# A change to a kernel

A Trainium2 kernel in raw Bass. Each change is traced through the code before it is run; then its result is given, and at the end why.

## The inputs

From the reference program:

~~~python
D_MODEL = 1024
BATCH = 1
SEQ = 512
DEPTH = 1
DEC_BATCH = 8
DEC_SEQ = 1
PAST_LEN = 2048
PAGE_SIZE = 128
HEAD_DIM = D_MODEL // 16
NSA_HEADS = 8
NSA_KV_HEADS = 2
NSA_GROUP = NSA_HEADS // NSA_KV_HEADS
MLSTM_HEADS = 4
POOL_GROUPS = 4
NSA_W = NSA_HEADS * HEAD_DIM
KV_W = NSA_KV_HEADS * HEAD_DIM
MLSTM_W = MLSTM_HEADS * HEAD_DIM
POOL_W = POOL_GROUPS * HEAD_DIM
MIX_W = NSA_W + MLSTM_W + POOL_W
IN_SPLITS = (NSA_W, 6 * KV_W, 3 * NSA_HEADS, 3 * MLSTM_W, 2 * MLSTM_HEADS, MLSTM_W, POOL_W)
IN_W = NSA_W + 6 * KV_W + 3 * NSA_HEADS + 3 * MLSTM_W + 2 * MLSTM_HEADS + MLSTM_W + POOL_W
CMP_STRIDE = 16
CMP_LEN = 2 * CMP_STRIDE
SLC_BLOCK = 64
SLC_RATIO = SLC_BLOCK // CMP_STRIDE
N_SEL = 16
WINDOW = 512
Q_BLOCK = 128
MLSTM_CHUNK = 64
POOL_WINDOWS = (2, 4, 8, 16)
POOL_STATE = 15
D_FF = 2816
FFN_CONV = 3
RMS_EPS = 1e-6
NEG = -1e30
FORCE = 1e6
kernel_name = 'hybrid_nsa_mlstm_pool_decoder_step'
~~~

The reference program's inputs, by name, type and shape:

~~~text
x_prompt: float32 [1, 512, 1024]
x_sample: float32 [8, 1, 1024]
cache_k: float32 [1, 160, 128, 2, 2, 64]
cache_v: float32 [1, 160, 128, 2, 2, 64]
cache_win_k: float32 [1, 8, 512, 2, 64]
cache_win_v: float32 [1, 8, 512, 2, 64]
state_mlstm_C: float32 [1, 8, 4, 64, 64]
state_mlstm_n: float32 [1, 8, 4, 64]
state_mlstm_m: float32 [1, 8, 4]
state_pool: float32 [1, 8, 15, 256]
state_ffn_conv: float32 [1, 8, 2, 5632]
page_table: int32 [8, 16]
c_prompt: float32 [1, 1024]
c_sample: float32 [8, 1024]
norm1_g: float32 [1, 1024]
norm2_g: float32 [1, 1024]
ada_w: float32 [1, 1024, 6144]
ada_b: float32 [1, 6144]
w_in: float32 [1, 1024, 2592]
nsa_cmp_pos: float32 [1, 2, 32, 64]
nsa_cmp_w: float32 [1, 2, 64, 64]
nsa_cmp_b: float32 [1, 2, 64]
mlstm_gate_b: float32 [1, 8]
pool_w: float32 [1, 4, 64, 64]
pool_scale: float32 [1, 256]
w_out: float32 [1, 1024, 1024]
ffn_w_up: float32 [1, 1024, 5632]
ffn_conv_w: float32 [1, 3, 5632]
ffn_conv_b: float32 [1, 5632]
ffn_w_down: float32 [1, 2816, 1024]
final_g: float32 [1024]
~~~

## The kernel

This version passes the check below. Parts that the changes do not touch are left out, as marked.

~~~python
from contextlib import ExitStack
import numpy as np
import concourse.bass as bass
from concourse import mybir
F32 = mybir.dt.float32
F32R = mybir.dt.float32r
I32 = mybir.dt.int32
ALU = mybir.AluOpType
ACT = mybir.ActivationFunctionType
AX = mybir.AxisListType.X
P = 128
D = 1024
KD = D // P
S = 512
NB = 8
T = S + NB
# ... lines 17 to 32 left out
EPS = 1e-6
(T_Q, T_KC, T_VC, T_KS, T_KW, T_MK, T_MQ, T_MO, T_PU, T_G, T_VS, T_VW, T_MV) = (0, 4, 5, 6, 7, 8, 10, 12, 14, 16, 17, 18, 19)
N_IN = 21
# ... lines 36 to 42 stand in the diff
def _layout(parts):
    at, out = 0, {}
    for name, n in parts:
# ... lines 46 to 48 left out
PAR, NPAR = _layout([("g1", 8), ("g2", 8), ("gf", 8), ("ada_b", 48), ("conv_w", 132), ("conv_b", 44), ("pool_s", 2),
                     ("wpos", 64), ("bk", 1), ("gate_b", 1), ("igb", 1), ("fgb", 1), ("c", 72),
                     ("cw", 256), ("bv", 128), ("pw", 256), ("mn", 64), ("mm", 1)])
CON, NCON = _layout([("ident", 128), ("ones", 128), ("mean", 128), ("cq", 128), ("ct", 128), ("cadd", 124), ("cmul", 124),
# ... lines 53 to 59 stand in the diff
        for j in range(half * FH, (half + 1) * FH):
            part2 += [("up", j, KD), ("up", FC + j, KD)]
        part2 += [(f"down{half}", m, FH) for m in range(KD)]
    return part1, part2
PART1, PART2 = plan()
N_A = 16 + N_IN
LATE = [("ada", t, KD) for t in range(40, 48)]
ITEMS = PART1 + PART2 + LATE
CHUNK0 = [sum(i[2] for i in ITEMS[:n]) for n in range(len(ITEMS) + 1)]
NSLOT = CHUNK0[-1] // KD
NMAIN = NSLOT - len(LATE)
SPLIT = [g for g in range(NMAIN) if g >= len(PART1) or PART1[g][0] == "in"]
PART2_AT = {(kind, t): m for m, (kind, t, _) in enumerate(PART2)}
def residuals(m):
    return sum(kind != "up" for kind, _, _ in PART2[:m + 1])
def last_up(j):
    return j % FH == FH - 1
def places():
    out = []
    for g in range(NSLOT):
        turn = (g - N_A) % (RAW + EXTRA)
# ... lines 81 to 87 stand in the diff
            out.append(("raw", (N_A + turn) % RAW))
        else:
            out.append(("raw", g % RAW))
    return out
TOKEN_ITEMS = [n for n, (kind, t, _) in enumerate(PART1) if kind == "in" and t >= N_FM]
PLACE = places()
BEFORE = [max((o for o in range(g) if PLACE[o] == PLACE[g]), default=None) for g in range(NSLOT)]
def events(first, last):
    soft = {9: "slc_exp", 18: "flip"}
    out, pend = [], []
    for n in range(first, last):
        kind, t, _ = PART1[n]
        out.append(("lin", n))
        out += pend
        pend = [("turn", n)] if kind == "ada" else []
        if n - N_A in soft:
            out.append(("soft", soft[n - N_A]))
        if (kind, t) == ("in", 3):
            pend.append(("q",))
        if kind == "in" and 4 <= t < 4 + 2 * NB:
            b = (t - 4) // 2
            out.append(("slc", b, t % 2))
            if t % 2:
                pend.append(("cmp", b))
                if b:
                    out.append(("blocks", b - 1))
            if (b, t % 2) == (NB - 1, 1):
# ... lines 115 to 125 stand in the diff
        def sb(name, shape, dt=F32):
            return ctx.enter_context(nc.sbuf_tensor(name, shape, dt))
        def sem(name):
            return ctx.enter_context(nc.semaphore(name))
        base = -(-nc.sbuf_base // 32) * 32
        arena = sb("arena", [P, 30210])
        def at(name, col, shape, dt=F32):
            return nc.alloc_sbuf_tensor_at(name, shape, dt, offset=base + 4 * col)
        mix = arena[:, 0:4160].rearrange("p (k n) -> p k n", k=KD)
        hR = at("hR", 4160, [P, 2, KD, T], F32R)
        fR = at("fR", 12480, [P, 2, FH, T], F32R)
# ... lines 137 to 143 stand in the diff
                  (big[:, 17 * T:17 * T + 2 * NPG * P], big[:, T_MK * T:T_MK * T + 2 * NPG * P])]
        x = sb("x", [P, KD, T])
        raw = sb("raw", [P, RAW, KD, P])
        wR = sb("wR", [P, 2, 2, KD, P], F32R)
# ... lines 148 to 152 left out
        mod = sb("mod", [P, 48, 9])
        sc = sb("sc", [P, KD, 32])
        sc2 = sb("sc2", [P, KD, 9])
        ab = sb("ab", [P, KD, 9])
        sq = sb("sq", [P, 2, T])
        rstd = sb("rstd", [P, T])
# ... lines 159 to 165 left out
        def lay(at, parts):
            out = []
            for n in parts:
# ... lines 169 to 180 stand in the diff
        tmpv = cst
        KEEP = 4160
        ctmp, kN, wj, dt_, wk, hN, r36, mro, hot = lay(KEEP, [1024, 1024, 1280, 1024, 256, 1024, 512, 512, HOT])
        mrow = arena[:, KEEP + 7168:KEEP + 8192].rearrange("p (a n) -> p a n", a=2)
        kN = kN.rearrange("p (t i n) -> p t i n", t=2, i=ST)
        dt_ = dt_.rearrange("p (a n) -> p a n", a=2)
        wj = (wj, arena[:, 0:1280])
        wk = [v.rearrange("p (j n) -> p j n", j=ST) for v in (wk, arena[:, 1280:1536])]
# ... lines 189 to 234 left out
        fold = sb("fold", [P, 32])
        place = arena[:, 28712:28896]
        strips = [slice(32 * j, 32 * j + 32) for j in range(4)]
# ... lines 238 to 240 left out
        ps = ctx.enter_context(nc.psum_tensor("ps", [P, 8, 512], F32))
        def con_(name, a=0, b=None, rows=P):
            at, n = CON[name]
            return con[0:rows, at + a:at + (n if b is None else b)]
        def par_(name, a=0, b=None, lo=0, hi=P):
            at, n = PAR[name]
            return par[lo:hi, at + a:at + (n if b is None else b)]
        ident = con_("ident")
        hr = [slice(0, HD), slice(HD, P)]
        x_landed, par_landed, con_landed = sem("x_landed"), sem("par_landed"), sem("con_landed")
        raw_landed = [sem(f"raw_landed{i}") for i in range(RAW)]
        early_landed = [sem(f"early_landed{i}") for i in range(EARLY_GROUP[-1] + 1)]
        extra_landed = [sem(f"extra_landed{i}") for i in range(EXTRA)]
        hi_ready, lo_ready = sem("hi_ready"), sem("lo_ready")
        slot_done = sem("slot_done")
        item_done = sem("item_done")
        tokens_done, tokens_evac = sem("tokens_done"), sem("tokens_evac")
        turn_done, turn_evac = sem("turn_done"), sem("turn_evac")
        h_hi, h_lo, hs_hi = sem("h_hi"), sem("h_lo"), sem("hs_hi")
        hot_landed, ltri_landed = sem("hot_landed"), sem("ltri_landed")
        f_ready, f_hi, f_lo = sem("f_ready"), sem("f_hi"), sem("f_lo")
# ... lines 262 to 267 left out
        rec_landed = sem("rec_landed")
        ffst_landed = sem("ffst_landed")
        memset_done = sem("memset_done")
# ... lines 271 to 277 stand in the diff
        qs_ready = sem("qs_ready")
        slc_scored, slc_evac = sem("slc_scored"), sem("slc_evac")
        comp_done, pooled_ready = sem("comp_done"), sem("pooled_ready")
        blocks_done, blocks_evac = sem("blocks_done"), sem("blocks_evac")
        cmp_scored, cmp_evac, sst_moved = sem("cmp_scored"), sem("cmp_evac"), [sem(f"sst_moved{i}") for i in range(2)]
        cwT_done, cwT_evac, wq_done, qw_ready, scm_ready = (sem("cwT_done"), sem("cwT_evac"), sem("wq_done"), sem("qw_ready"),
# ... lines 284 to 312 left out
        def item_ready(eng, n):
            c = CHUNK0[n + 1]
            if c % KD == 0:
                eng.wait_ge(slot_done, c // KD)
            else:
# ... lines 318 to 337 stand in the diff
        block = ctx.enter_context(nc.Block())
        @block.sync
        def _(sp):
            def load_slot(g):
                old = BEFORE[g]
                if old in SPLIT:
                    sp.wait_ge(lo_ready, SPLIT.index(old) + 1)
                elif old is not None:
                    sp.wait_ge(slot_done, old + 1)
                sp.dma_start(raw_slot(g), wst[g, :, :].rearrange("p (k n) -> p k n", k=KD)).then_inc(landed(g), 16)
# ... lines 348 to 351 left out
            def load_half(i):
# ... lines 353 to 356 left out
                for j, pg in enumerate(page_numbers(i)):
                    sp.dma_start(pages[:, s, j, :], cacheA[bass.ds(pg, 1), :, :].rearrange("a p n -> (a p) n"))\
                      .then_inc(cache_landed[s], 16)
            for k in range(KD):
                sp.dma_start(x[:, k, :], xT[:, k, :]).then_inc(x_landed, 16)
                if k == 1:
                    sp.dma_start(par[:, :], par_d).then_inc(par_landed, 16)
# ... lines 364 to 371 stand in the diff
            sp.wait_ge(comp_done, 2 * NB)
            sp.wait_ge(slc_scored, 2 * NB)
            for b in range(0, NB, 4):
                sp.dma_start(kwin[:, b:b + 4, :], winK[:, b:b + 4, :]).then_inc(win_landed, 16)
            sp.wait_ge(evac_act, N_A)
# ... lines 377 to 441 left out
            sp.wait_ge(h_hi, 2 * KD)
            sp.wait_ge(h_lo, 2 * KD)
# ... lines 444 to 446 left out
            with sp.Fori(0, rounds) as q:
                for s in range(RAW):
                    sp.wait_ge(lo_ready, q * RAW + (SPLIT.index(g0 + s - RAW) + 1))
                    sp.dma_start(raw[:, (g0 + s) % RAW, :, :],
                                 wst[bass.ds(q * RAW + (g0 + s), 1), :, :].rearrange("a p (k n) -> (a p) k n", k=KD))\
                      .then_inc(raw_landed[(g0 + s) % RAW], 16)
            for g in range(g0 + rounds * RAW, NMAIN):
                load_slot(g)
            sp.wait_ge(f_lo, FC)
# ... lines 456 to 464 left out
        def _(pool):
# ... lines 466 to 469 left out
            def value_products(h):
                b, s = h // 2, h % 2
                pool.wait_ge(cache_landed[s], 16 * HALF * (b + 1))
                if h:
                    pool.wait_ge(vmul_used, h)
                nc.gpsimd.tensor_tensor(tmpv.rearrange("p (a n j) -> p a n j", a=HALF, j=16),
                                        pages[:, s, :, 2 * P:3 * P].rearrange("p a (n j) -> p a n j", j=16),
                                        par_("wpos", 32, 48).unsqueeze(1).unsqueeze(1).broadcast_to([P, HALF, 8, 16]),
                                        ALU.mult).then_inc(vmul_ready, 1)
            chain = [0]
            def link(ins):
                chain[0] += 1
                ins.then_inc(pool_step, 1)
                pool.wait_ge(pool_step, chain[0])
            def pool_heads():
                for t in range(2):
# ... lines 486 to 500 left out
                    link(G.tensor_scalar(md[:, t, 16:S], md[:, t, 16:S], con_("rw", t, t + 1), None, ALU.mult))
                    link(G.tensor_tensor(md[:, t, 16:S], md[:, t, 16:S], pT[:, T_PU + t, 16:S], ALU.subtract))
# ... lines 503 to 507 left out
                            link(G.tensor_tensor(zsum[hr[g], t, :], zsum[hr[g], t, :], zs[hr[g], t, :, c], ALU.add))
                    link(G.tensor_scalar(zsum[:, t, :], zsum[:, t, :], con_("rw", t, t + 1), None, ALU.mult))
# ... lines 510 to 517 stand in the diff
                    pool.wait_ge(rec_landed, 32)
                    pool.wait_ge(mmix_ready, 1)
                    pool_heads()
                if i == N_IN + 2:
                    for v, (hq, b, r) in enumerate(UNITS):
# ... lines 523 to 529 stand in the diff
                nc.gpsimd.tensor_tensor(wR[:, i % 2, 1, :, :], raw[:, g % RAW, :, :], wR[:, i % 2, 0, :, :].bitcast(F32),
                                        ALU.subtract).then_inc(lo_ready, 1)
# ... lines 532 to 581 stand in the diff
                    n = ev[1]
                    if n >= 2:
# ... lines 584 to 591 stand in the diff
                    product(n)
                elif ev[0] == "turn":
                    n = ev[1]
                    pe.wait_ge(evac_act, n + 1)
                    if count["turn"] >= 2:
                        pe.wait_ge(turn_evac, count["turn"] - 1)
                    mm(ps[:, 2 * (n % 2) + 1, 0:9], turned(n, count["turn"]), fold[:, 0:9], start=True, stop=True).then_inc(turn_done, 1)
                    count["turn"] += 1
                elif ev[0] == "tokens":
                    n = ev[1]
                    pe.wait_ge(evac_act, n + 1)
# ... lines 603 to 606 left out
                elif ev[0] == "slc":
                    _, b, s = ev
                    pe.wait_ge(cache_landed[s], 16 * HALF * (b + 1))
                    pe.wait_ge(qs_ready, 1)
                    if count["slc"]:
                        pe.wait_ge(slc_evac, count["slc"])
# ... lines 613 to 624 left out
                elif ev == ("q",):
                    pe.wait_ge(qs_ready, 1)
                    pe.wait_ge(cwT_evac, 1)
                    mm(ps[:, 4, 256:256 + 64], kct[:, 0:P], qs[:, :, :], start=True, stop=True)
                    mm(ps[0:64, 4, 320:321], qs[:, :, :], par_("bk"), start=True, stop=True).then_inc(wq_done, 1)
# ... lines 630 to 640 left out
                elif ev[0] == "blocks":
# ... lines 642 to 646 left out
                    mm(ps[0:NCB, 5, 0:P], con_("ones", 0, NCB, 1), par_("bv", hi=1), start=False, stop=True)\
                        .then_inc(blocks_done, 1)
                elif ev[0] == "cmp":
                    b = ev[1]
                    pe.wait_ge(cmp_evac, b + 1)
                    mm(ps[0:64, 7, 0:NCB], place[:, 56 - 8 * b:120 - 8 * b], scs[:, b % 2, 0:NCB], start=(b == 0), stop=False)
                    mm(ps[0:64, 7, 0:NCB], place[:, 120 - 8 * b:184 - 8 * b], scs[:, b % 2, 1:NCB + 1], start=False, stop=(b == NB - 1))\
                        .then_inc(cmp_scored, 1)
            for ev in EVENTS_A:
# ... lines 656 to 662 stand in the diff
            for t in range(2):
                for i in range(ST):
                    last = nc.tensor.transpose(ps[:, 4 + t, i * P:(i + 1) * P], pT[:, T_MK + t, i * P:(i + 1) * P], ident)
            last.then_inc(kn_T, 1)
            for c, t in enumerate([T_MQ, T_MQ + 1, T_MK, T_MK + 1, T_G]):
# ... lines 668 to 675 left out
            mm(ps[0:NCP, 6, P:2 * P], con_("ones", 0, NCP, 1), par_("bv", hi=1), start=False, stop=True).then_inc(blocks_done, 1)
# ... lines 677 to 704 left out
            mm(ps[0:64, 6, 384 + NB:384 + 2 * NB], qs[:, :, :], sT[:, T_KW, :], start=True, stop=True).then_inc(snew_done, 1)
            def row_broadcast(hh):
# ... lines 707 to 710 left out
                mm(ps[:, 7, :], hot[0:4, hh * P:(hh + 1) * P], mro[0:4, :], start=True, stop=True).then_inc(bc_done, 1)
# ... lines 712 to 727 left out
            for q in range(21):
# ... lines 729 to 737 left out
                if q == 14:
                    pe.wait_ge(imp_in, 1)
                    pe.wait_ge(bc_evac, 4)
                    mm(ps[0:64, 7, 0:NCB], con_("grp", rows=64), scm[:, 0:NCB], start=True, stop=True).then_inc(imp_done, 1)
# ... lines 742 to 746 left out
                    last = nc.tensor.transpose(ps[:, 4 + t, i * P:(i + 1) * P], hN[:, i, t * P:(t + 1) * P], ident)
            last.then_inc(hT_done, 1)
            pe.wait_ge(wsc_evac, 2)
# ... lines 750 to 756 stand in the diff
                mm(ps[:, 4 + t, :], par_("pw", t * P, (t + 1) * P), md[:, t, :], start=True, stop=True)
                last = mm(ps[:, 6, t * NB:(t + 1) * NB], par_("pw", t * P, (t + 1) * P), mds[:, t, :], start=True, stop=True)
            last.then_inc(pool_mm, 1)
# ... lines 760 to 830 left out
            for m, (kind, t, _) in enumerate(PART2):
                if m >= 2:
                    old, ot, _ = PART2[m - 2]
# ... lines 834 to 838 left out
                if kind == "out" and t == KD - 1:
                    norm_total(1)
                    for i in range(len(LATE)):
                        raw_wait(pe, NMAIN + i)
# ... lines 843 to 851 left out
            norm_total(2)
        @block.scalar
        def _(act):
            A = nc.scalar.activation
            chain = [0]
            def link(ins):
                chain[0] += 1
                ins.then_inc(act_step, 1)
                act.wait_ge(act_step, chain[0])
# ... lines 861 to 877 stand in the diff
                g = SPLIT[i]
                raw_wait(act, g)
                if i >= 2:
# ... lines 881 to 887 stand in the diff
                    A(hR[:, 0, k, 0:S], sq[:, k % 2, 0:S], ACT.Identity, bias=mod[:, shift + k, 0:1]).then_inc(h_hi, 1)
            nc.scalar.preload_act_table_set("natural_log_exp_and_others")
            act.wait_ge(par_landed, 16)
            A(sc2[:, :, :], par_("c").rearrange("p (k n) -> p k n", k=KD), ACT.Exp, scale=-1.0).then_inc(silu_exp, 1)
            act.wait_ge(cwT_done, 1)
            A(kct[:, 0:P], ps[:, 6, 0:P], ACT.Identity).then_inc(cwT_evac, 1)
# ... lines 894 to 900 stand in the diff
                    act.wait_ge(turn_done, count["turn"] + 1)
# ... lines 902 to 916 stand in the diff
                        if n >= N_A and n in BEFORE:
                            load_weights(BEFORE.index(n))
                        if count["ada"] >= 2:
                            act.wait_ge(turn_done, count["ada"] - 1)
                        A(turned(n, count["ada"]), ps[:, 2 * (n % 2), 0:P], ACT.Identity).then_inc(evac_act, 1)
                        count["ada"] += 1
                        return
                    scale = SCALE if T_MK <= t < T_MK + 2 else 1.0
                    two = ps[:, 2 * (n % 2):2 * (n % 2) + 2, 0:TH]
                    if t < N_FM:
                        A(sT[:, t, :], two[:, 1, TH - NB:TH], ACT.Identity, scale=scale)
                        A(pT[:, t, :].rearrange("p (a n) -> p a n", a=2), two, ACT.Identity, scale=SCALE if t < T_KC else scale)\
                            .then_inc(evac_act, 1)
                    else:
                        if TOKEN_ITEMS.index(n) >= 2:
                            act.wait_ge(tokens_done, TOKEN_ITEMS.index(n) - 1)
                        A(sq[:, n % 2, :].rearrange("p (a n) -> p a n", a=2), two, ACT.Identity).then_inc(evac_act, 1)
                    if t == 3:
                        act.wait_ge(evac_act, n + 1)
# ... lines 936 to 940 left out
                elif ev[0] == "tokens":
                    n = ev[1]
                    t = PART1[n][1]
                    act.wait_ge(tokens_done, TOKEN_ITEMS.index(n) + 1)
# ... lines 945 to 947 left out
                    if t < T_MV:
                        A(vn[:, :, (t - T_VS) * P:(t - T_VS + 1) * P], one.rearrange("p (i n) -> p i n", i=ST),
                          ACT.Identity).then_inc(tokens_evac, 1)
                    else:
# ... lines 952 to 954 left out
                        A(vm[:, :, 2 * (t - T_MV):2 * (t - T_MV) + 2, 0:HD], v, ACT.Identity).then_inc(tokens_evac, 1)
                elif ev[0] == "slc":
                    _, b, s = ev
                    count["slc"] += 1
                    act.wait_ge(slc_scored, count["slc"])
# ... lines 960 to 962 left out
                    A(sst[:, at:at + 256], ps[:, 6, s * 256:s * 256 + 256], ACT.Identity).then_inc(slc_evac, 1)
                    if s:
                        if b >= 2:
                            act.wait_ge(cmp_scored, b - 1)
                        A(scs[:, b % 2, :], ps[:, 4, b % 2 * P:b % 2 * P + P], ACT.Identity).then_inc(cmp_evac, 1)
                        act.wait_ge(slc_evac, 2 * b + 2)
                        for j in range(4):
                            r = 32 * j + b % 4 * 8
                            act.dma_start(sall[8 * b:8 * b + 8, 0:2048].rearrange("p (s j n) -> p s j n", s=2, j=4)[:, :, j, :],
                                          sst[r:r + 8, b % 2 * S:b % 2 * S + S].rearrange("p (s n) -> p s n", s=2)).then_inc(sst_moved[b % 2], 16)
                elif ev[0] == "blocks":
                    act.wait_ge(blocks_done, ev[1] + 1)
                    A(vc[0:NCB, ev[1], :], ps[0:NCB, 5, 0:P], ACT.Identity).then_inc(blocks_evac, 1)
                elif ev == ("cmp", NB - 1):
                    act.wait_ge(cmp_scored, NB)
                    A(scm[:, 0:NCB], ps[0:64, 7, 0:NCB], ACT.Identity, bias=ssx[:, 14:15]).then_inc(scm_ready, 1)
# ... lines 979 to 985 stand in the diff
                act.wait_ge(moved, 64 * NB // 2)
            act.wait_ge(pooled_ready, NB + 1)
            for t in range(2):
                last = A(kN[:, t, :, :], ps[:, 4 + t, :].rearrange("p (i n) -> p i n", i=ST), ACT.Identity)
            last.then_inc(kn_evac, 1)
            act.wait_ge(sn_T, 1)
            A(sn[0:NB, 0:512], ps[0:NB, 0, :], ACT.Identity)
            last = A(sn[0:NB, 6 * P:7 * P], ps[0:NB, 1, 0:P], ACT.Identity)
# ... lines 994 to 999 left out
            A(vcp[0:NCP, :], ps[0:NCP, 6, P:2 * P], ACT.Identity).then_inc(blocks_evac, 1)
            act.wait_ge(az_ready, 1)
            link(A(lfo[0:4, :], lfo[0:4, :], ACT.Exp, scale=-1.0))
            A(lfo[0:4, :], lfo[0:4, :], ACT.Ln, bias=1.0).then_inc(ln_ready, 1)
            for q in range(2):
                act.wait_ge(wsc_done, q + 1)
                A(sst[:, q * S:(q + 1) * S], ps[:, 2, :], ACT.Identity).then_inc(wsc_evac, 1)
                act.wait_ge(wsc_evac, q + 1)
                for j in range(4):
                    b = 4 * q + j
                    act.dma_start(swin[8 * b:8 * b + 8, 0:S], sst[40 * j:40 * j + 8, q * S:(q + 1) * S]).then_inc(w_moved, 16)
# ... lines 1011 to 1015 left out
            for q in range(16):
# ... lines 1017 to 1019 left out
                for head in ([0] if q == 0 else [hh + 1] if j == 2 and hh < 3 else []):
                    act.wait_ge(bc_done, head + 1)
                    A(mrow[:, head % 2, :], ps[:, 7, :], ACT.Identity).then_inc(bc_evac, 1)
# ... lines 1023 to 1028 left out
                if q == 11:
# ... lines 1030 to 1032 left out
                    A(scm[:, 0:NCB], scm[:, 0:NCB], ACT.Exp, bias=ssx[:, 1:2], scale=SCALE, accum_out=ssx[:, 2:3]).then_inc(sx_out, 1)
                if q == 13:
                    act.wait_ge(sx_in, 2)
                    A(swin[0:64, 0:T], swin[0:64, 0:T], ACT.Exp, bias=ssx[:, 4:5], scale=SCALE, accum_out=ssx[:, 5:6]).then_inc(sx_out, 1)
                if q == 14:
                    act.wait_ge(saz_ready, 1)
                    link(A(mv[:, 4:5], mv[:, 4:5], ACT.Exp, scale=-1.0))
                    A(mv[:, 4:5], mv[:, 4:5], ACT.Ln, bias=1.0).then_inc(sln_ready, 1)
# ... lines 1041 to 1055 left out
            for k in range(NU + 3):
                if k >= 3:
# ... lines 1058 to 1062 left out
                    A(prT[:, v % 2, :, 0:n], ps[:, 4:6, 0:n], ACT.Identity).then_inc(pt_act, 1)
                if k < NU:
# ... lines 1065 to 1068 left out
                    for g in range(2):
                        last = A(pr[k % 3][:, g, 0:n], ps[:, 2 * (k % 2) + g, 0:n], ACT.Exp,
                                 bias=nmx[:, k % 2, g:g + 1], accum_out=sm[:, k % 2, g:g + 1])
                    last.then_inc(p_exp, 1)
            N2 = len(PART1)
            for k in range(KD):
                if k == 0:
                    act.wait_ge(mix_ready, 1)
                A(hR[:, 0, k, :], mix[:, k, :], ACT.Identity).then_inc(h_hi, 1)
            nhi = N_IN + 2
            def f_high(j):
                act.wait_ge(f_ready, j + 1)
                if j == FH:
                    act.wait_ge(evac_dve, residuals(PART2_AT["down0", KD - 1]))
                A(fR[:, 0, j % FH, :], yab[:, 1, :], ACT.Identity).then_inc(f_hi, 1)
            for m, (kind, t, _) in enumerate(PART2):
# ... lines 1085 to 1094 left out
                if kind == "out":
                    act.wait_ge(x_ready, t + 1)
                    squares(1, t)
                    if t == KD - 1:
# ... lines 1099 to 1102 left out
                        A(lateT.rearrange("p (a n) -> p a n", a=2), ps[:, 6:8, :], ACT.Identity).then_inc(late_evac, 1)
                elif kind == "up":
# ... lines 1105 to 1112 left out
                    if b == 1 and j:
                        act.wait_ge(f_lo, j)
                    if v == 0:
                        act.wait_ge(zero_done, 1)
                    A(zb[:, b, 2:T + 2].rearrange("p (a n) -> p a n", a=2), ps[:, 2 * (n % 2):2 * (n % 2) + 2, 0:TH],
                      ACT.Identity).then_inc(y_ready, 1)
                    act.wait_ge(y_ready, 2 * v + 1)
                    A(yab[:, b, :], zb[:, b, 2:T + 2], ACT.Identity, bias=par_("conv_b", t, t + 1),
                      scale=par_("conv_w", 3 * t + 2, 3 * t + 3)).then_inc(y_ready, 1)
# ... lines 1122 to 1140 left out
        def _(dve):
            V = nc.vector
            chain = [0]
            def link(ins):
                chain[0] += 1
                ins.then_inc(dve_step, 1)
                dve.wait_ge(dve_step, chain[0])
            def root(n):
                dve.wait_ge(root_ready, n + 1)
# ... lines 1150 to 1156 stand in the diff
                link(V.tensor_tensor(sc2[:, :, 0:NB], x[:, :, S:T], rstd[:, S:T].unsqueeze(1).broadcast_to([P, KD, NB]), ALU.mult))
                link(V.tensor_tensor(sc2[:, :, 0:NB], sc2[:, :, 0:NB], ab[:, :, 1:9], ALU.mult))
                V.tensor_tensor(sc2[:, :, 0:NB], sc2[:, :, 0:NB], mod[:, shift:shift + KD, 1:9], ALU.add).then_inc(h_sample, 1)
                for k in range(KD + 1):
                    if k < KD:
# ... lines 1162 to 1168 stand in the diff
                        V.scalar_tensor_tensor(hR[:, 1, k - 1, 0:S], sq[:, (k - 1) % 2, 0:S], mod[:, shift + k - 1, 0:1],
                                               hR[:, 0, k - 1, 0:S].bitcast(F32), ALU.add, ALU.subtract)\
                            .then_inc(h_lo, 1)
                        dve.wait_ge(h_lo, n * 2 * KD + k)
            def half_sums(h):
                b, s = h // 2, h % 2
                dve.wait_ge(vmul_ready, h + 1)
                V.tensor_reduce(poolA.rearrange("p k n -> p (k n)")[:, 64 * s:64 * s + 64], tmpv.rearrange("p (n j) -> p n j", j=16),
# ... lines 1177 to 1201 left out
            link(V.memset(sc[:, :, :], 0.0))
            link(V.memset(place[:, :], 0.0))
            dve.wait_ge(silu_exp, 1)
            link(V.tensor_scalar(sc2[:, :, :], sc2[:, :, :], 1.0, None, ALU.add))
            link(V.reciprocal(sc2[:, :, :], sc2[:, :, :]))
            dve.wait_ge(con_landed, 16)
            link(V.tensor_reduce(fold[:, :], ident.rearrange("p (j c) -> p c j", j=4), AX, ALU.add))
# ... lines 1209 to 1219 stand in the diff
                    half_sums(h)
                if b >= 2:
                    dve.wait_ge(blocks_done, b - 1)
                V.tensor_tensor(pooled[:, b % 2, 0:NCB], poolA.rearrange("p k n -> p (k n)")[:, 0:NCB],
                                poolB.rearrange("p k n -> p (k n)")[:, 1:NCB + 1], ALU.add).then_inc(pooled_ready, 1)
                dve.wait_ge(pooled_ready, b + 1)
            dve.wait_ge(evac_act, N_A)
# ... lines 1227 to 1230 left out
            V.tensor_tensor(pooled[:, :, 0:NCP], poolA[:, :, 0:NCP], poolB[:, :, 1:NCP + 1], ALU.add).then_inc(pooled_ready, 1)
# ... lines 1232 to 1293 left out
                link(V.tensor_tensor(mv[:, 2:3], mv[:, 1:2], par_("mm"), ALU.add))
# ... lines 1295 to 1427 left out
            for k in range(NU + 5):
                if k < NU:
                    hq, i, r = UNITS[k]
                    two = ps[:, 2 * (k % 2):2 * (k % 2) + 2, :]
# ... lines 1432 to 1434 left out
                    V.tensor_reduce(nmx[:, k % 2, :], two[:, :, 0:(i + 1) * P], AX, ALU.max, negate=True).then_inc(mx_ready, 1)
# ... lines 1436 to 1474 left out
            for k in range(KD):
                dve.wait_ge(h_hi, KD + k + 1)
                V.tensor_tensor(hR[:, 1, k, :], mix[:, k, :], hR[:, 0, k, :].bitcast(F32), ALU.subtract).then_inc(h_lo, 1)
            def residual(m, gate, done):
                kind, t, _ = PART2[m]
# ... lines 1480 to 1493 left out
            def f_low(j):
                dve.wait_ge(f_hi, j + 1)
                V.tensor_tensor(fR[:, 1, j % FH, :], yab[:, 1, :], fR[:, 0, j % FH, :].bitcast(F32), ALU.subtract).then_inc(f_lo, 1)
# ... lines 1497 to 1569 left out
def _stream(w):
    ada, w_in, w_out, up, down = (np.asarray(w[n])[0] for n in ("ada_w", "w_in", "w_out", "ffn_w_up", "ffn_w_down"))
# ... lines 1572 to 1578 left out
    src = {"ada": _chunks(ada), "in": _chunks(cols), "out": _chunks(rows), "up": _chunks(up), "down": _chunks(down)}
# ... lines 1580 to 1617 left out
    put("mm", np.tile(np.asarray(w["state_mlstm_m"])[0].T.reshape(32, 1), (4, 1)))
    return p
def kernel(**w):
# ... lines 1621 to 1664 left out
    new = lambda a, b: np.stack([a, b], axis=1)
# ... lines 1666 to 1681 left out
~~~

## The check

Each version is built for the chip and then run in the instruction-level simulator with its race detector on. The run must end, and the outputs must be finite and agree with the reference within bounds. A version can fail by a data race, a semaphore race, a deadlock, NaN or inf, wrong values, a read of memory that it has not written, or a refusal by the build. The simulator fills memory that was never written with NaN and refuses most reads of bytes that still belong to an earlier tile.

## Change 1, to the kernel above

~~~diff
--- before.py
+++ after.py
@@ -36,7 +36,7 @@
 N_FM = 17
 TH = T // 2
 EARLY = 16
-EARLY_GROUP = [0, 1, 2, 2, 3, 3, 3, 3, 4, 4, 4, 4, 5, 5, 5, 5]
+EARLY_GROUP = [i // 4 for i in range(EARLY)]
 EXTRA = 3
 RAW = 3
 FH = FC // 2
@@ -53,7 +53,7 @@
                      ("rw", 2), ("rcnt", 32), ("grp", 64), ("newm", 8)])
 HOT = 4 * P
 def plan():
-    part1 = [("ada", t, KD) for t in range(16)] + [("in", t, KD) for t in range(N_IN)]
+    part1 = [("ada", t + s, KD) for c in range(4) for t in (8 + 2 * c, 2 * c) for s in range(2)] + [("in", t, KD) for t in range(N_IN)]
     part1 += [("ada", t, KD) for t in range(16, 40)]
     part2 = [("out", m, KD) for m in range(KD)]
     for half in range(2):
@@ -81,7 +81,7 @@
         if g < EARLY:
             out.append(("early", g))
         elif g >= NMAIN:
-            out.append(("early", g - NMAIN))
+            out.append(("late", g - NMAIN))
         elif N_A <= g < len(PART1) and turn >= RAW:
             out.append(("extra", turn - RAW))
         elif N_A <= g < len(PART1):
@@ -115,11 +115,8 @@
                 pend.append(("blocks", b))
         if kind == "in" and t >= N_FM:
             pend.append(("tokens", n))
-        if n == 15:
-            out += pend
-            pend = []
     return out + pend
-EVENTS_A, EVENTS_B = events(0, N_A), events(N_A, len(PART1))
+EVENTS_A, EVENTS_B = events(18, N_A), events(N_A, len(PART1))
 def trunk_kernel(nc, xT, wst, par_d, con_d, hot_d, ltri_d, pt_d, cacheA, cacheV, winK, winV, mC, mst, plst, ffst,
                  o_y, o_fm, o_vn, o_st, o_snv, o_wk, o_wv, o_C, o_m, o_pool, o_sC, o_sn, o_sm, o_spool, o_ffp, o_ffs):
     with ExitStack() as ctx:
@@ -137,7 +134,8 @@
         big = arena[:, 12480:27464]
         pT = big[:, 0:17 * T].rearrange("p (t n) -> p t n", t=17)
         pages = big[:, 17 * T:17 * T + 2 * HALF * 384].rearrange("p (s j n) -> p s j n", s=2, j=HALF)
-        early = [v[:, g * D:(g + 1) * D] for v in (big, arena[:, 4160:12480]) for g in range(EARLY // 2)]
+        early = [arena[:, 0:D], arena[:, D:2 * D]] + [big[:, g * D:(g + 1) * D] for g in (12, 13, 8, 9, 10, 11, 4, 5, 6, 7, 0, 1, 2, 3)]
+        late = [big[:, g * D:(g + 1) * D] for g in range(len(LATE))]
         extra = [arena[:, 4160 + at:4160 + at + D] for at in (1024, 2048, 6144)]
         kwin = big[:, 17 * T:17 * T + NB * S].rearrange("p (b n) -> p b n", b=NB)
         vpages = [v.rearrange("p (s j n) -> p s j n", s=2, j=NPG) for v in
@@ -169,12 +167,12 @@
                 out.append(arena[:, at:at + n])
                 at += n
             return out
-        qw, poolA, poolB, scs, modn, sst = lay(0, [17 * P - 112, P, P, 2 * P, 256, 1024])
+        qw, poolA, poolB, scs, _, sst = lay(0, [17 * P - 112, P, P, 2 * P, 256, 1024])
         tmp = qw[:, 0:S]
         scs = scs.rearrange("p (a n) -> p a n", a=2)
         poolA = poolA.rearrange("p (k n) -> p k n", k=2)
         poolB = poolB.rearrange("p (k n) -> p k n", k=2)
-        modn = modn.rearrange("p (a n) -> p a n", a=2)
+        modw = sst.rearrange("p (a n) -> p a n", a=2)
         sn, gN, cout, smr, cst = lay(27464, [1152, 96, 260, 214, 1024])
         gN = gN.rearrange("p (i n) -> p i n", i=ST)
         cout = cout.rearrange("p (h n) -> p h n", h=4)
@@ -271,7 +269,8 @@
         early_out, state_out, end_out = sem("early_out"), sem("state_out"), sem("end_out")
         late_done, late_evac, late_turned = sem("late_done"), sem("late_evac"), sem("late_turned")
         sum_ready, total_done = sem("sum_ready"), sem("total_done")
-        sq_ready, sq_used, root_ready = sem("sq_ready"), sem("sq_used"), sem("root_ready")
+        sq_ready, root_ready = sem("sq_ready"), sem("root_ready")
+        group_turned, mod_ready = sem("group_turned"), sem("mod_ready")
         eps_ready, silu_exp, silu_ready = sem("eps_ready"), sem("silu_exp"), sem("silu_ready")
         xn_ready, h_sample = sem("xn_ready"), sem("h_sample")
         evac_act, evac_dve = sem("evac_act"), sem("evac_dve")
@@ -318,20 +317,22 @@
                 eng.wait_ge(item_done, sum(CHUNK0[i + 1] % KD != 0 for i in range(n + 1)))
         def raw_slot(g):
             kind, i = PLACE[g]
-            return raw[:, i] if kind == "raw" else (early if kind == "early" else extra)[i].rearrange("p (k n) -> p k n", k=KD)
+            return raw[:, i] if kind == "raw" else {"early": early, "extra": extra, "late": late}[kind][i].rearrange("p (k n) -> p k n", k=KD)
         def landed(g):
             kind, i = PLACE[g]
-            if kind == "early":
+            if kind in ("early", "late"):
                 return early_landed[EARLY_GROUP[i]]
             return {"raw": raw_landed, "extra": extra_landed}[kind][i]
         def raw_wait(eng, g):
             kind, i = PLACE[g]
-            shared = EARLY_GROUP.count(EARLY_GROUP[i]) if kind == "early" else 1
-            eng.wait_ge(landed(g), 16 * shared * PLACE[:g + 1].count(PLACE[g]))
+            if kind in ("early", "late"):
+                eng.wait_ge(landed(g), 64 if kind == "early" else 128)
+            else:
+                eng.wait_ge(landed(g), 16 * PLACE[:g + 1].count(PLACE[g]))
         def windows_moved(eng):
             eng.wait_ge(w_moved, 16 * NB)
         def turned(n, i):
-            return modn[:, i % 2, :] if n < 16 else sq[:, i % 2, 0:P]
+            return sq[:, i % 2, 0:P]
         NE = 2 * NB
         UNITS = [(hq, i, r) for hq in range(G) for i in range(ST) for r in range(2)]
         OFF = [0, 512, 896, 1152]
@@ -364,8 +365,10 @@
                     sp.dma_start(con[:, :], con_d).then_inc(con_landed, 16)
             sp.wait_ge(table_landed, 16)
             half = 0
-            for g in range(N_A + RAW):
+            for g in [*range(8), 16, 17, *range(8, 16), *range(18, N_A + RAW)]:
                 load_slot(g)
+                if g == 18:
+                    sp.wait_ge(slot_done, 8)
                 if g in (18, 19) or (half >= 2 and half < 2 * NB and g >= half + 22):
                     load_half(half)
                     half += 1
@@ -510,8 +513,7 @@
                     last = G.tensor_tensor(mds[:, t, :], zsum[:, t, :], sT[:, T_PU + t, :], ALU.subtract)
                 last.then_inc(pool_ready, 1)
             pool.wait_ge(par_landed, 16)
-            value_products(0)
-            half = 1
+            half = 0
             for i, g in enumerate(SPLIT):
                 if i == N_IN:
                     pool.wait_ge(con_landed, 16)
@@ -523,7 +525,7 @@
                         pool.wait_ge(fac_ready, v + 1)
                         nc.gpsimd.tensor_scalar(pr[v % 3][:, 1, 0:(b + 1) * P], pr[v % 3][:, 1, 0:(b + 1) * P], fac[:, v % 2, 1:2], None, ALU.mult)\
                             .then_inc(p_pool, 1)
-                if i == 3 or (7 <= i < N_IN):
+                if i in (2, 3) or (7 <= i < N_IN):
                     value_products(half)
                     half += 1
                 pool.wait_ge(hi_ready, i + 1)
@@ -532,50 +534,82 @@
         @block.tensor
         def _(pe):
             mm = nc.tensor.matmul
-            def norm_sum(k):
-                pe.wait_ge(sq_ready, k + 1)
-                mm(ps[:, 4, 0:TH], con_("mean"), sq[:, k % 2, 0:TH], start=(k == 0), stop=(k == KD - 1))
-                mm(ps[:, 5, 0:TH], con_("mean"), sq[:, k % 2, TH:T], start=(k == 0), stop=(k == KD - 1)).then_inc(sq_used, 1)
             def norm_total(n):
-                pe.wait_ge(sum_ready, n * (KD - 1))
+                pe.wait_ge(sum_ready, (n + 1) * (KD - 1))
                 mm(ps[:, 4, 0:TH], con_("mean"), rstd[:, 0:TH], start=True, stop=True)
                 mm(ps[:, 5, 0:TH], con_("mean"), rstd[:, TH:T], start=True, stop=True).then_inc(total_done, 1)
             PASSES = [(0, 0), (0, 1), (1, 0)]
+            def chunk(n, j):
+                kind, t, chunks = ITEMS[n]
+                a = 2 * (n % 2)
+                g, k = (CHUNK0[n] + j) // KD, (CHUNK0[n] + j) % KD
+                i = SPLIT.index(g)
+                if j == 0 or k == 0:
+                    pe.wait_ge(lo_ready, i + 1)
+                if (kind, t) in (("in", 0), ("out", 0), ("up", 0)):
+                    v = ("in", "out", "up").index(kind)
+                    pe.wait_ge(h_hi, v * KD + j + 1)
+                    pe.wait_ge(h_lo, v * KD + j + 1)
+                if kind in ("down0", "down1") and t == 0:
+                    pe.wait_ge(f_lo, FH * (kind == "down1") + j + 1)
+                src = fR if kind[:4] == "down" else hR
+                for q, (wp, hp) in enumerate(PASSES):
+                    for half in range(2):
+                        last = mm(ps[:, a + half, 0:TH], wR[:, i % 2, wp, k, :], src[:, hp, j, half * TH:(half + 1) * TH],
+                                  start=(j == 0 and q == 0), stop=(j == chunks - 1 and q == 2))
+                if k == KD - 1:
+                    last.then_inc(slot_done, 1)
+                elif j == chunks - 1:
+                    last.then_inc(item_done, 1)
             def product(n):
                 kind, t, chunks = ITEMS[n]
-                a = 2 * (n % 2)
                 if kind == "ada":
                     raw_wait(pe, n)
                     for k in range(KD):
-                        last = mm(ps[strips[k % 4], a, 0:P], sc[:, k, :], raw_slot(n)[:, k, :], start=(k < 4), stop=(k >= 4))
+                        last = mm(ps[strips[k % 4], 2 * (n % 2), 0:P], sc[:, k, :], raw_slot(n)[:, k, :], start=(k < 4), stop=(k >= 4))
                     last.then_inc(slot_done, 1)
                     return
                 for j in range(chunks):
-                    g, k = (CHUNK0[n] + j) // KD, (CHUNK0[n] + j) % KD
-                    i = SPLIT.index(g)
-                    if j == 0 or k == 0:
-                        pe.wait_ge(lo_ready, i + 1)
-                    if (kind, t) in (("in", 0), ("out", 0), ("up", 0)):
-                        v = ("in", "out", "up").index(kind)
-                        pe.wait_ge(h_hi, v * KD + j + 1)
-                        pe.wait_ge(h_lo, v * KD + j + 1)
-                    if kind in ("down0", "down1") and t == 0:
-                        pe.wait_ge(f_lo, FH * (kind == "down1") + j + 1)
-                    src = fR if kind[:4] == "down" else hR
-                    for q, (wp, hp) in enumerate(PASSES):
-                        for half in range(2):
-                            last = mm(ps[:, a + half, 0:TH], wR[:, i % 2, wp, k, :], src[:, hp, j, half * TH:(half + 1) * TH],
-                                      start=(j == 0 and q == 0), stop=(j == chunks - 1 and q == 2))
-                    if k == KD - 1:
-                        last.then_inc(slot_done, 1)
-                    elif j == chunks - 1:
-                        last.then_inc(item_done, 1)
+                    chunk(n, j)
+            def group_products(c):
+                raw_wait(pe, 4 * c)
+                for i in range(4):
+                    for k in range(KD):
+                        last = mm(ps[strips[k % 4], 6 + c % 2, i * P:(i + 1) * P], sc[:, k, :], raw_slot(4 * c + i)[:, k, :],
+                                  start=(k < 4), stop=(k >= 4))
+                last.then_inc(slot_done, 4)
+            def group_turns(c):
+                pe.wait_ge(evac_act, 4 * c + 4)
+                if c >= 2:
+                    pe.wait_ge(mod_ready, c - 1)
+                for i in range(4):
+                    last = mm(ps[:, 4 + c % 2, 264 + i * 9:273 + i * 9], modw[:, c % 2, i * P:(i + 1) * P], fold[:, 0:9], start=True, stop=True)
+                last.then_inc(group_turned, 1)
             pe.wait_ge(con_landed, 16)
             pe.wait_ge(par_landed, 16)
             nc.tensor.transpose(ps[:, 6, 0:P], par_("cw", 0, P), ident).then_inc(cwT_done, 1)
-            for k in range(KD):
-                norm_sum(k)
             pe.wait_ge(silu_ready, 1)
+            pe.wait_ge(cwT_evac, 1)
+            group_products(0)
+            norm_total(0)
+            pe.wait_ge(root_ready, 1)
+            group_turns(0)
+            group_products(1)
+            group_turns(1)
+            for j in range(2):
+                chunk(16, j)
+                chunk(17, j)
+            group_products(2)
+            for j in range(2, 4):
+                chunk(16, j)
+                chunk(17, j)
+                if j == 2:
+                    group_turns(2)
+            group_products(3)
+            group_turns(3)
+            for j in range(4, KD):
+                chunk(16, j)
+                chunk(17, j)
             count = {"slc": 0, "turn": 0}
             def step(ev):
                 if ev[0] == "lin":
@@ -584,8 +618,6 @@
                         pe.wait_ge(evac_act, n - 1)
                         if n - 2 in TOKEN_ITEMS:
                             pe.wait_ge(tokens_evac, TOKEN_ITEMS.index(n - 2) + 1)
-                        if PART1[n - 2][0] == "ada" and PART1[n][0] == "in":
-                            pe.wait_ge(turn_evac, sum(i[0] == "ada" for i in PART1[:n - 1]))
                     if n == N_A + 1:
                         pe.wait_ge(pcx_ready, 1)
                         pe.wait_ge(cout_ready, 1)
@@ -656,7 +688,6 @@
                 step(ev)
             pe.wait_ge(evac_act, N_A)
             pe.wait_ge(tokens_evac, len(TOKEN_ITEMS))
-            pe.wait_ge(turn_evac, 16)
             pe.wait_ge(blocks_evac, NB)
             pe.wait_ge(cmp_evac, NB)
             pe.wait_ge(slc_evac, NE)
@@ -750,7 +781,7 @@
             for ev in EVENTS_B:
                 step(ev)
             pe.wait_ge(evac_act, len(PART1))
-            pe.wait_ge(turn_evac, 40)
+            pe.wait_ge(turn_evac, 24)
             pe.wait_ge(spT_evac, 1)
             pe.wait_ge(pool_ready, 1)
             for t in range(2):
@@ -861,17 +892,13 @@
             def load_weights(g):
                 act.dma_start(raw_slot(g), wst[g, :, :].rearrange("p (k n) -> p k n", k=KD)).then_inc(landed(g), 16)
             def squares(n, k):
-                if n == 0 and k >= 2:
-                    act.wait_ge(sq_used, k - 1)
-                if n and k >= 3:
-                    act.wait_ge(sum_ready, (n - 1) * (KD - 1) + k - 2)
-                A(rstd[:, :] if n and k == 0 else sq[:, k % 2, :], x[:, k, :], ACT.Square).then_inc(sq_ready, 1)
+                if k >= 3:
+                    act.wait_ge(sum_ready, n * (KD - 1) + k - 2)
+                A(rstd[:, :] if k == 0 else sq[:, k % 2, :], x[:, k, :], ACT.Square).then_inc(sq_ready, 1)
             def root(n):
                 if n == 0:
                     act.wait_ge(eps_ready, 1)
-                    act.wait_ge(sq_used, KD)
-                else:
-                    act.wait_ge(total_done, n)
+                act.wait_ge(total_done, n + 1)
                 link(A(rstd[:, :].rearrange("p (a n) -> p a n", a=2), ps[:, 4:6, 0:TH], ACT.Ln, bias=eps[:, :]))
                 A(rstd[:, :], rstd[:, :], ACT.Exp, scale=-0.5).then_inc(root_ready, 1)
             def hi(i):
@@ -881,7 +908,7 @@
                     act.wait_ge(slot_done, SPLIT[i - 2] + 1)
                 A(wR[:, i % 2, 0, :, :], raw[:, g % RAW, :, :], ACT.Identity).then_inc(hi_ready, 1)
             def normed(n, shift):
-                act.wait_ge(h_sample, n + 1)
+                act.wait_ge(h_sample, 5)
                 A(hR[:, 0, :, S:T], sc2[:, :, 0:NB], ACT.Identity).then_inc(hs_hi, 1)
                 for k in range(KD):
                     act.wait_ge(xn_ready, n * KD + k + 1)
@@ -894,7 +921,28 @@
             for k in range(KD):
                 act.wait_ge(x_landed, 16 * KD)
                 squares(0, k)
+            def group_read(c):
+                act.wait_ge(slot_done, 4 * c + 4)
+                if c >= 2:
+                    act.wait_ge(group_turned, c - 1)
+                A(modw[:, c % 2, :], ps[:, 6 + c % 2, :], ACT.Identity).then_inc(evac_act, 4)
+            def group_high(c):
+                act.wait_ge(h_sample, c + 1)
+                A(hR[:, 0, 2 * c:2 * c + 2, S:T], sc2[:, 2 * c:2 * c + 2, 0:NB], ACT.Identity).then_inc(hs_hi, 1)
+                for k in (2 * c, 2 * c + 1):
+                    act.wait_ge(xn_ready, k + 1)
+                    A(hR[:, 0, k, 0:S], sq[:, k % 2, 0:S], ACT.Identity, bias=mod[:, k, 0:1]).then_inc(h_hi, 1)
+            group_read(0)
             root(0)
+            group_read(1)
+            group_high(0)
+            hi(0)
+            hi(1)
+            group_high(1)
+            group_read(2)
+            group_high(2)
+            group_read(3)
+            group_high(3)
             count = {"slc": 0, "ada": 0, "turn": 0}
             def step(ev):
                 if ev[0] == "turn":
@@ -902,15 +950,11 @@
                     t = PART1[ev[1]][1]
                     A(mod[:, t, :], ps[:, 2 * (ev[1] % 2) + 1, 0:9], ACT.Identity, bias=par_("ada_b", t, t + 1)).then_inc(turn_evac, 1)
                     count["turn"] += 1
-                    if t == 15:
-                        hi(0)
-                        act.wait_ge(turn_evac, 16)
-                        normed(0, 0)
                     return
                 if ev[0] == "lin":
                     n = ev[1]
                     kind, t, _ = PART1[n]
-                    if kind == "in" and n < SPLIT[-1] and SPLIT.index(n) + 1 < N_IN:
+                    if kind == "in" and n > 16 and SPLIT.index(n) + 1 < N_IN:
                         hi(SPLIT.index(n) + 1)
                     item_ready(act, n)
                     if kind == "ada":
@@ -979,7 +1023,7 @@
                 elif ev == ("soft", "slc_exp"):
                     act.wait_ge(sx_in, 3)
                     A(sall[:, :], sall[:, :], ACT.Exp, bias=ssx[:, 7:8], scale=SCALE, accum_out=ssx[:, 8:9]).then_inc(sx_out, 1)
-            for ev in EVENTS_A:
+            for ev in [("lin", 16), ("lin", 17)] + EVENTS_A:
                 step(ev)
             act.wait_ge(kn_T, 1)
             for moved in sst_moved:
@@ -1150,7 +1194,7 @@
             def add_squares(n, k):
                 dve.wait_ge(sq_ready, n * KD + k + 1)
                 V.tensor_tensor(rstd[:, :], rstd[:, :], sq[:, k % 2, :], ALU.add).then_inc(sum_ready, 1)
-                dve.wait_ge(sum_ready, (n - 1) * (KD - 1) + k)
+                dve.wait_ge(sum_ready, n * (KD - 1) + k)
             def normed(n, gain, scale, shift):
                 link(V.scalar_tensor_tensor(ab[:, :, :], mod[:, scale:scale + KD, :], 1.0,
                                             par_(gain).unsqueeze(2).broadcast_to([P, KD, 9]), ALU.add, ALU.mult))
@@ -1162,7 +1206,7 @@
                         V.scalar_tensor_tensor(sq[:, k % 2, 0:S], x[:, k, 0:S], ab[:, k, 0:1], rstd[:, 0:S], ALU.mult, ALU.mult)\
                             .then_inc(xn_ready, 1)
                     if k == 0:
-                        dve.wait_ge(hs_hi, n + 1)
+                        dve.wait_ge(hs_hi, 5)
                         link(V.tensor_tensor(hR[:, 1, :, S:T], sc2[:, :, 0:NB], hR[:, 0, :, S:T].bitcast(F32), ALU.subtract))
                     else:
                         dve.wait_ge(h_hi, n * 2 * KD + k)
@@ -1209,11 +1253,42 @@
             V.tensor_copy(place[:, 56:64], fold[:, 0:8])
             V.tensor_copy(place[:, 120:128], fold[:, 8:16])
             V.tensor_tensor(sc[:, :, 0:9], sc2[:, :, :], par_("c").rearrange("p (k n) -> p k n", k=KD), ALU.mult).then_inc(silu_ready, 1)
+            for k in range(1, KD):
+                add_squares(0, k)
+            def group_mod(c):
+                dve.wait_ge(group_turned, c + 1)
+                new = ps[:, 4 + c % 2, 264:300].rearrange("p (t c) -> p t c", c=9)
+                for i, t in enumerate((8 + 2 * c, 2 * c)):
+                    last = V.tensor_tensor(mod[:, t:t + 2, :], new[:, 2 * i:2 * i + 2, :],
+                                           par_("ada_b", t, t + 2).unsqueeze(2).broadcast_to([P, 2, 9]), ALU.add)
+                last.then_inc(mod_ready, 1)
+                dve.wait_ge(mod_ready, c + 1)
+                two = slice(2 * c, 2 * c + 2)
+                link(V.scalar_tensor_tensor(ab[:, two, :], mod[:, 8 + 2 * c:10 + 2 * c, :], 1.0,
+                                            par_("g1", 2 * c, 2 * c + 2).unsqueeze(2).broadcast_to([P, 2, 9]), ALU.add, ALU.mult))
+            def group_normed(c):
+                two = slice(2 * c, 2 * c + 2)
+                link(V.tensor_tensor(sc2[:, two, 0:NB], x[:, two, S:T], rstd[:, S:T].unsqueeze(1).broadcast_to([P, 2, NB]), ALU.mult))
+                link(V.tensor_tensor(sc2[:, two, 0:NB], sc2[:, two, 0:NB], ab[:, two, 1:9], ALU.mult))
+                V.tensor_tensor(sc2[:, two, 0:NB], sc2[:, two, 0:NB], mod[:, two, 1:9], ALU.add).then_inc(h_sample, 1)
+                for k in (2 * c, 2 * c + 1):
+                    V.scalar_tensor_tensor(sq[:, k % 2, 0:S], x[:, k, 0:S], ab[:, k, 0:1], rstd[:, 0:S], ALU.mult, ALU.mult)\
+                        .then_inc(xn_ready, 1)
+                dve.wait_ge(hs_hi, c + 1)
+                link(V.tensor_tensor(hR[:, 1, two, S:T], sc2[:, two, 0:NB], hR[:, 0, two, S:T].bitcast(F32), ALU.subtract))
+                for k in (2 * c, 2 * c + 1):
+                    dve.wait_ge(h_hi, k + 1)
+                    V.scalar_tensor_tensor(hR[:, 1, k, 0:S], sq[:, k % 2, 0:S], mod[:, k, 0:1], hR[:, 0, k, 0:S].bitcast(F32),
+                                           ALU.add, ALU.subtract).then_inc(h_lo, 1)
+                    dve.wait_ge(h_lo, k + 1)
+            dve.wait_ge(x_landed, 16 * KD)
+            group_mod(0)
             root(0)
+            group_normed(0)
+            for c in range(1, 4):
+                group_mod(c)
+                group_normed(c)
             half_sums(0)
-            dve.wait_ge(turn_evac, 16)
-            dve.wait_ge(x_landed, 16 * KD)
-            normed(0, "g1", 8, 0)
             sample_query()
             for b in range(NB):
                 for h in range(2 * b + (b == 0), 2 * b + 2):
~~~

### Trace

1. Hunks in order.
- `EARLY_GROUP` becomes four groups of four; `early_landed` shrinks from 6 to 4 semaphores.
- `plan` reorders the first 16 `ada` items; the late slots get their own `"late"` place.
- `EVENTS_A` starts at item 18, and the flush at n=15 goes.
- `early` moves to arena 0:2048 and `big`; `late` is `big` 0:8192; `modw` aliases `sst`.
- `sq_used` leaves; `group_turned` and `mod_ready` come.
- `raw_slot`, `landed`, `raw_wait` and `turned` follow. SP loads slots 16 and 17 after 0..7 and waits `slot_done` 8 before the pages.
- Pool's first `value_products` moves to i=2.
- PE gets `chunk`, `group_products` (banks 6, 7) and `group_turns` (banks 4, 5, columns 264:300); `turn_evac` totals drop by 16.
- ACT gets `group_read` and `group_high`; DVE gets `group_mod` and `group_normed`.

2. Plan order. For c=0 the list gives t = 8, 9, 0, 1; for c=3 it gives 14, 15, 6, 7. `group_mod` pairs `new[:, 0:2]` with t=8+2c and `new[:, 2:4]` with t=2c, so tables match. The window 264:300 is 36 floats = 4×9. `_stream` is left out in part, so its use of `ITEMS` cannot be read.

3. Early memory. Slots 0, 1 lie at arena 0:2048, slots 2, 3 at `big` 12288:14336, 4..7 at 8192:12288, 8..11 at 4096:8192, 12..15 at 0:4096. Could the pages, from `big` 8840, overwrite unread weights? Only slots 2..7 reach there, and `sp.wait_ge(slot_done, 8)` comes after the second `then_inc(slot_done, 4)`, hence after those reads. `pT[:, 0]` is written after `item_ready(16)`, that is `slot_done` 17. `hR` at 4160:12480 no longer shares bytes with any early slot, so writing `hR` while groups 2, 3 run is allowed. `qw` covers arena 0:2064; its printed early writers come after the groups; lines 1177 to 1201 are partly unseen.

4. Landing counts. Each early group gets 4×16 = 64, and the wait is for 64, all four transfers. Late slots 0..7 add 64 to groups 0 and 1, and the wait is 128. Late slots now have `BEFORE` None. Does a lost wait matter? It was only `slot_done` 1..8, and SP passes `evac_act` `N_A` long before its printed tail, so the early waits of 64 are over. The late load lines themselves are left out.

5. Square sum. ACT k=0 writes `rstd`, k=1 and 2 write `sq`; k=3 waits `sum_ready` 1, k=7 waits 5. DVE adds k=1..7, waiting `sq_ready` k+1. `norm_total(0)` waits 7 and gives `total_done` 1; n=1 waits 14. `root(n)` waits n+1. The add's own wait is `n * (KD - 1) + k`. These agree.

6. Startup cycle check. PE: group 0 products after `silu_ready` and `cwT_evac`, giving `slot_done` 4; then `norm_total(0)`; then it waits `root_ready` 1. ACT: `group_read(0)` gives `evac_act` 4, then `root(0)`. DVE sends `silu_ready` before its adds, and those wait only on `sq_ready` and their own `sum_ready`, so ACT's squares can finish. PE `group_turns(0)`, products 1 (`slot_done` 8), ACT `group_read(1)` (`evac_act` 8), PE `group_turns(1)`. DVE `group_mod(0)`, `group_normed(0)`, with ACT `group_high(0)` answering through `hs_hi` 1 and `h_hi` 2. Nothing waits backwards.

7. Middle trip. PE chunks j=0, 1 wait `lo_ready` 1, 2 and `h_hi`, `h_lo` up to 2. ACT runs `hi(0)`, `hi(1)` right after `group_high(0)`, and Pool's i=0, 1 have no value product. Then products 2 give `slot_done` 12. ACT `group_high(1)` needs `h_sample` 2, which needs `group_turned` 2, already sent. PE j=2 needs `h_hi` 3; `group_turns(2)` needs `evac_act` 12 from `group_read(2)`, which waits `slot_done` 12 and `group_turned` 1, and `mod_ready` 1.

8. Last trip. j=3, products 3 (`slot_done` 16), `group_turns(3)` on `evac_act` 16 and `mod_ready` 2; ACT's `group_high(2)` before `group_read(3)` needs `group_turned` 3, sent after j=2. Chunks 4..7 need `h_hi` up to 8 from groups 2 and 3. The cycle closes without deadlock.

9. Pool and SP. Pool at i=2 waits for half 0, sent by SP after `slot_done` 8. At i=3 `value_products(1)` waits `vmul_used` 1 from `half_sums(0)`, which follows `group_normed(3)`; that needs only `lo_ready` 2. Product count is 2+14 = 16, as before. SP's slot 19 waits `lo_ready` 1.

10. PSUM. Does `start` for i=1 damage i=0 in the same bank? The Trainium skill's PSUM page says the flag clears bits, not data, over bank and quadrant, and the i=0 sums are complete by then. Products 2 reuse bank 6 after `evac_act` 4. Bank 4 of `group_turns(0)` follows ACT's read through `root_ready`; turns 2 follow `mod_ready` 1. Chunks 16 and 17 interleave in banks 0, 1 and 2, 3, so neither clears the other. Later `slc` and `q` users of 4 and 6 come after chunk j=6, whose `h_lo` 7 implies all DVE reads. No collision remains.

11. Shared buffers. `sq` is rewritten for c+1 only after DVE waited `h_hi` 2c+2 and its own `h_lo`. `modw` half 0 is rewritten after `group_turned` 1; `sst` is next written after `slc_scored`, later in PE order. ACT's `mod` bias is read after `h_sample`, which follows `mod_ready`. The sample columns reach PE through `hs_hi`, then the linked subtraction, then `h_lo`.

12. Handover. ACT runs `lin` 16, 17; item 17 starts `hi(2)`, which waits `slot_done` 17. Item 18 on PE waits `evac_act` 17, so banks 0, 1 are free. Items 16 and 17 had no other events (t=0, 1). `turn` counts run 0..23, and PE's end wait is 24. `h_sample` and `hs_hi` reach 5 in the second norm. An unseen wait on `turn_evac` 40 would hang; none is printed.

13. Operand legality. `group_mod` has one PSUM input and one SBUF broadcast, legal for VectorE. Increments of 4 on a matmul and an ACTIVATE: the Trainium skill's front page says compute semaphores increment by 1, without saying a larger increment is refused. This stays as residual doubt. All waits are exact multiples of 4 there.

14. Weighing. No printed line shows a race, a cycle or a wrong index. The riskiest new access is the page load over early slots 2..7, closed by `sp.wait_ge(slot_done, 8)`. Residual risks are the increment of 4 and hidden `turn_evac` waits. The version is expected to pass.

Verdict before the run: it passes the check (chance of passing: 82 in 100).

### Result

The version passed the check. It also gave the right result on a Trainium2 chip.

## Why change 1 passed

A near version failed with a data race:

~~~text
PsumBankConflict: PSUM bank conflict (core 0): PE WRITE(ps) and the earlier Activation READ(ps) both use PSUM bank 6, partitions 0-31, and nothing orders them: the earlier instruction is Activation instruction #2 and engine PE is only synchronized with Activation instructions through #1.
Prior Instruction I-9540 : ACT Activation wait:S[cwT_done]>=1 out=[dt.float32@kct_set:[[128, 128], [1, 128]]] in=[dt.float32@ps_set+3072:[[4096, 128], [1, 128]], 0, 1, 0] func=ActivationFunctionType.Identity  update:S[cwT_evac]++1
[cut]
~~~

From that version to this one:

~~~diff
--- before.py
+++ after.py
@@ -590,4 +590,5 @@
             nc.tensor.transpose(ps[:, 6, 0:P], par_("cw", 0, P), ident).then_inc(cwT_done, 1)
             pe.wait_ge(silu_ready, 1)
+            pe.wait_ge(cwT_evac, 1)
             group_products(0)
             norm_total(0)
~~~

A place where this change can break is PSUM bank 6 at startup. PE transposes `cw` into `ps[:, 6, 0:P]`, and ACT copies that bank into `kct`. The new `group_products(0)` then writes bank 6, through `6 + c % 2`.

`silu_ready` does not order that copy. ACT issues the `silu_exp` activation before the copy, and of ACT's work DVE needs only `silu_exp` on the way to `silu_ready`. The added `pe.wait_ge(cwT_evac, 1)` waits for the copy itself, since `cwT_evac` is raised by that activation.

The near version lacked exactly this line. Its message names the prior instruction I-9540, which waits `cwT_done`, reads `ps` into `kct` and updates `cwT_evac`. It says PE was synchronized with ACT only through #1, while the read is #2. The PE side is cut; likely it is the first matmul of `group_products(0)`.

The rule is in the message and on the Trainium skill's PSUM page: two engines may not touch one bank and quadrant unordered. In the kernel before the change, `ada` products used `ps[strips[k % 4], a, 0:P]` with `a = 2 * (n % 2)`, so banks 0 and 2, and `norm_sum` used 4 and 5. The printed `("q",)` step waited `cwT_evac` before reading `kct`.

The trace in hindsight. The forecast was right. Step 6 names the deciding order, "group 0 products after `silu_ready` and `cwT_evac`", but only while looking for a cycle. Step 10, the PSUM step, lists the reuse of bank 6 after `evac_act` 4 and never asks about ACT's earlier read of the transposed `cw` there, so the real risk was closed only in passing. Step 14 ranked the page load as riskiest instead.

Steps 2, 3, 4 and 12 leave something to left-out lines. The result settles step 13's doubt: increments of 4 were accepted, and the chip run was right. It also settles step 12's: no hidden `turn_evac` wait hung.

To carry over. To be checked when a change moves matmuls into another PSUM bank: list every earlier access to that bank by another engine and find what orders it, such as a wait on the increment of that instruction or of a later compute instruction of its engine; a semaphore that rests only on an earlier instruction of that engine, as DVE's `silu_ready` rests on ACT's `silu_exp` here, does not cover it.
